# A change to a kernel

A Trainium2 kernel in Tile. Each change is traced through the code before it is run; then its result is given, and at the end why.

## The inputs

From the reference program:

~~~python
D_MODEL = 1024
BATCH = 1
SEQ = 1024
DEPTH = 1
DEC_BATCH = 1
DEC_SEQ = 32
PAST_LEN = 256
CHUNK = 64
N_HEADS = 8
HEAD_DIM = 64
SB_WIDTH = N_HEADS * HEAD_DIM
CONV_WIDTH = 512
CONV_K = 3
PLE_DIM = 256
D_FF = 4 * D_MODEL
Q_BLOCK = 128
EPS = 1e-6
SPLITS = tuple(int(s) for s in np.cumsum([SB_WIDTH, SB_WIDTH, SB_WIDTH, CONV_WIDTH, CONV_WIDTH, CONV_WIDTH, D_MODEL]))
N_PROJ = 3 * SB_WIDTH + 3 * CONV_WIDTH + 2 * D_MODEL
kernel_name = "stick_breaking_shortconv_griffin_step"
_drawn_inputs = setup_inputs
def setup_inputs(seed: int = 0) -> dict:
    key = jax.random.key(seed)
    ks = jax.random.split(key, 24)
    f32 = jnp.float32
    n = lambda k, shape, s: jax.random.normal(k, shape, f32) * s
    return {
        "x_prompt": n(ks[0], (BATCH, SEQ, D_MODEL), 1.0),
        "x_sample": n(ks[1], (DEC_BATCH, DEC_SEQ, D_MODEL), 1.0),
        "p_prompt": n(ks[2], (DEPTH, BATCH, SEQ, PLE_DIM), 1.0),
        "p_sample": n(ks[3], (DEPTH, DEC_BATCH, DEC_SEQ, PLE_DIM), 1.0),
        "cache_k": n(ks[4], (DEPTH, DEC_BATCH, PAST_LEN, N_HEADS, HEAD_DIM), 1.0),
        "cache_v": n(ks[5], (DEPTH, DEC_BATCH, PAST_LEN, N_HEADS, HEAD_DIM), 1.0),
        "cache_conv": n(ks[6], (DEPTH, DEC_BATCH, CONV_K - 1, CONV_WIDTH), 1.0),
        "g_mix": 1.0 + n(ks[7], (DEPTH, D_MODEL), 0.02),
        "w_in": n(ks[8], (DEPTH, D_MODEL, N_PROJ), D_MODEL ** -0.5),
        "conv_w": n(ks[9], (DEPTH, CONV_K, CONV_WIDTH), CONV_K ** -0.5),
        "w_attn_out": n(ks[10], (DEPTH, SB_WIDTH, D_MODEL), SB_WIDTH ** -0.5),
        "w_conv_out": n(ks[11], (DEPTH, CONV_WIDTH, D_MODEL), CONV_WIDTH ** -0.5),
        "w_o": n(ks[12], (DEPTH, D_MODEL, D_MODEL), D_MODEL ** -0.5),
        "g_ffn": 1.0 + n(ks[13], (DEPTH, D_MODEL), 0.02),
        "w_up": n(ks[14], (DEPTH, D_MODEL, D_FF), D_MODEL ** -0.5),
        "w_down": n(ks[15], (DEPTH, D_FF, D_MODEL), D_FF ** -0.5),
        "g_ple": 1.0 + n(ks[16], (DEPTH, D_MODEL), 0.02),
        "w_ple_gate": n(ks[17], (DEPTH, D_MODEL, D_MODEL), D_MODEL ** -0.5),
        "w_ple": n(ks[18], (DEPTH, PLE_DIM, D_MODEL), PLE_DIM ** -0.5),
        "g_final": 1.0 + n(ks[19], (D_MODEL,), 0.02),
    }
def setup_inputs(seed=0):
    import zlib
    import numpy as np
    out = dict(_drawn_inputs(seed))
    spreads = {}
    factors = {'g_ffn': 3.448, 'g_ple': 8.0, 'g_final': 2.839}
    for name, (base, spread) in spreads.items():
        noise = np.random.default_rng([zlib.crc32(name.encode()), seed]).standard_normal(out[name].shape)
        drawn = base * np.exp(spread * noise) if base else spread * noise
        out[name] = __import__('jax').numpy.asarray(drawn.astype(out[name].dtype))
    for name, factor in factors.items():
        out[name] = (out[name] * factor).astype(out[name].dtype)
    return out
~~~

## The kernel

This version passes the check below. Parts that the changes do not touch are left out, as marked.

~~~python
from contextlib import ExitStack
from functools import partial
import concourse.bass as bass
import concourse.tile as tile
from concourse import mybir
from concourse.masks import make_identity
from concourse._compat import with_exitstack
F32 = mybir.dt.float32
F32R = mybir.dt.float32r
AF = mybir.ActivationFunctionType
ALU = mybir.AluOpType
PSUM = bass.MemoryType.PSUM
P = 128
D = 1024
KD = D // P
SEQ = 1024
DEC = 32
T = SEQ + DEC
TT = T // 3
NTT = 3
PAST = 256
NH = 8
HD = 64
SB = 512
CW = 512
PLE = 256
DFF = 4096
NSET_ = DFF // (2 * P)
EPS = 1e-6
HALVES = ("B11", "B21", "B22", "T1", "T2", "T3", "T4")
NBUF = 34
RB = 4
# ... lines 33 to 41 stand in the diff
ORDER = "LSAFBFG"
START = 2.5
MM = {mybir.EngineType.Activation, mybir.EngineType.PE, mybir.EngineType.DVE, mybir.EngineType.Pool}
@with_exitstack
def tile_step(
    ctx: ExitStack,
    tc: tile.TileContext,
    xf, xr_, pT, ckT, cache_v, vecs,
    w_in, w_attn_out, w_conv_out, w_o, w_up, w_down, w_ple_gate, w_ple,
    y_main, y_last, k_out, v_out, v_sample, conv_out,
):
    nc = tc.nc
    cpool = ctx.enter_context(tc.tile_pool(name="cpool", bufs=1))
    bpool = ctx.enter_context(tc.tile_pool(name="bpool", bufs=NBUF))
    wraw = ctx.enter_context(tc.tile_pool(name="wraw", bufs=RB))
    wsp = ctx.enter_context(tc.tile_pool(name="wsp", bufs=2))
    dpool = ctx.enter_context(tc.tile_pool(name="dpool", bufs=1, space=bass.MemoryType.DRAM))
    def blk(name, dt=F32, shape=None):
        return bpool.tile(shape or [P, T], dt, tag="B", name=name)
    ts = [slice(t * TT, (t + 1) * TT) for t in range(NTT)]
    ident = cpool.tile([P, P], F32, name="ident")
    make_identity(nc, ident)
    ones = cpool.tile([P, P], F32, name="ones")
    nc.vector.memset(ones, 1.0)
    eps_t = cpool.tile([P, 1], F32, name="eps_t")
    nc.vector.memset(eps_t, EPS)
    keep = cpool.tile([P, DEC], F32, name="keep")
    drop = cpool.tile([P, DEC], F32, name="drop")
    for m_, a_, b_ in ((keep, 1.0, 0.0), (drop, 0.0, 1.0)):
        nc.gpsimd.memset(m_, a_)
        for p_ in range(4):
            r_ = m_[32 * p_ : 32 * p_ + 32, :]
            nc.gpsimd.affine_select(
                r_, r_, pattern=[[-1, DEC]], compare_op=ALU.is_gt, fill=b_, base=0, channel_multiplier=1
            )
    vecT = cpool.tile([P, 52], F32, name="vecT")
    nc.scalar.dma_start(vecT, vecs)
    gmix, gffn, gple, gfin = (vecT[:, 8 * j : 8 * j + 8] for j in range(4))
    cwT = vecT[:, 32:44]
    ccT = vecT[:, 44:52]
    def raw_w(w, n, kb, name):
        raw = wraw.tile([P, kb, P], F32, tag="raw", name=f"raw_{name}")
        nc.sync.dma_start(raw, w[n])
        return raw
    def load_w(w, n, kb, name, raw=None):
# ... lines 87 to 91 left out
        nc.vector.tensor_tensor(lo, raw, hi.bitcast(F32), op=ALU.subtract)
        return hi, lo
    def gemm(ps, w, c0, xh, xl, cols, order=None):
# ... lines 95 to 98 left out
            nc.tensor.matmul(ps, wh, xh[k][:, cols], start=(k == order[0]), stop=False)
            nc.tensor.matmul(ps, wh, xl[k][:, cols], start=False, stop=False)
            nc.tensor.matmul(ps, wl, xh[k][:, cols], start=False, stop=(k == order[-1]))
    def split(src, name):
        h = blk(f"{name}h", F32R)
        l = blk(f"{name}l", F32R)
        nc.scalar.copy(h, src)
        nc.vector.tensor_tensor(l, src, h.bitcast(F32), op=ALU.subtract)
        return h, l
    TH = T // 2
    TQ = TH // 2
    halves = [slice(0, TH), slice(TH, T)]
    quarters = [slice(t * TQ, (t + 1) * TQ) for t in range(4)]
    oper = {k: [None] * 4 for k in ("B11", "B12", "B21", "B22", "T1", "T2", "T3", "T4")}
    add, sub = ALU.add, ALU.subtract
    dve, pool = nc.vector.tensor_tensor, nc.gpsimd.tensor_tensor
    raws, ws, side = {}, {}, []
    wpool, pools, turn = [None], [], [0]
    spare_ps = []
    def group(name, n=TT):
        if spare_ps:
            return spare_ps.pop(0)[:, :n]
        p_ = pools[turn[0] % len(pools)]
        turn[0] += 1
        return p_.tile([P, 384], F32, tag="g", name=name)[:, :n]
    def operand(k, j):
        oper[k][j] = d = blk(f"{k}_{j}", F32R, [P, 2, TH])
        return d
    def mix(out, a, g, b, op):
        nc.vector.scalar_tensor_tensor(out, a, g, b, op0=ALU.mult, op1=op)
    def part_t(k, j, src):
        d = operand(k, j)
        nc.scalar.copy(d[:, 0, :], src)
        dve(d[:, 1, :], src, d[:, 0, :].bitcast(F32), op=sub)
    def half_w(src, name):
        h = wpool[0].tile([P, 4, P], F32R, tag="sh", name=f"sh{name}", bufs=SHB)
        nc.scalar.copy(h, src)
        l = wpool[0].tile([P, 4, P], F32R, tag="sl", name=f"sl{name}", bufs=SHB)
        dve(l, src, h.bitcast(F32), op=sub)
        return h, l
    def even_odd(w):
        return [tuple(x[:, i::2, :] for x in w) for i in range(2)]
    def fetch_pair(s_, w, n):
        raws[s_] = [raw_w(w, i, KD, f"{s_}_{i - n}") for i in (n, n + 1)]
# ... lines 143 to 151 stand in the diff
            w.update(zip(("A11", "A12"), even_odd(load_w(None, 0, KD, f"{s_}", raw=r1))))
# ... lines 153 to 162 stand in the diff
            if g is not first or s_ not in held_p:
                steps.setdefault(n, []).append(g)
        for n in range(max(at) + 1):
            for f in steps.get(n, ()):
                f()
            yield
    held_p, c11 = {}, {}
    early_raw, early_w = {}, {}
    def early_fetch(s_, w, n):
        early_raw[s_] = raw_w(w, n, KD, f"e{s_}")
    def early_split(s_):
        early_w[s_] = even_odd(load_w(None, 0, KD, f"e{s_}", raw=early_raw.pop(s_)))
    def early_first(s_, t):
        p_ = early_ps[s_, t] = products(f"e{s_}_{t}", ((early_w[s_][0], "B11"),), quarters[t])
        nc.scalar.copy(held_p[s_][:, quarters[t]], p_)
    def early_second(s_, t):
        p_ = early_ps.pop((s_, t))
        products("", ((early_w[s_][1], "B21"),), quarters[t], p_)
        return p_
    early_ps = {}
    def products(name, terms, c, p_=None, ks=range(4), first=None, last=True):
        new = p_ is None if first is None else first
        if p_ is None:
            p_ = group(f"ps_{name}", TQ)
        n = 0
        for (wh, wl), b in terms:
            for k in ks:
                o, z = oper[b][k], last and n == len(ks) * len(terms) - 1
                on = dict(skip_group_check=not (new and last))
                nc.tensor.matmul(p_, wh[:, k, :], o[:, 0, c], start=new and n == 0, stop=False, **on)
                nc.tensor.matmul(p_, wh[:, k, :], o[:, 1, c], start=False, stop=False, **on)
                nc.tensor.matmul(p_, wl[:, k, :], o[:, 0, c], start=False, stop=z, **on)
                n += 1
        return p_
    def seven(s_, m1, m2, last, after=None):
        after = after or {}
        w = ws.pop(s_)
        u2, s5 = ([wpool[0].tile([P, TQ], F32, tag=k, name=f"{k}_{s_}{t}") for t in range(2)] for k in ("u2", "s5"))
        q = [(t, quarters[t], quarters[2 + t]) for t in range(2)]
        x, z = [None] * 2, [None] * 2
        def product(a, b, t, on=None):
            return products(f"{a}{s_}_{t}", ((w[a], b),), quarters[t], on)
        def done(k):
            after.get(k, int)()
        if s_ in held_p:
# ... lines 208 to 212 left out
            for t, a, b in q:
                x[t] = product("S2", "T2", t)
                nc.scalar.copy(u2[t], x[t])
                dve(s5[t], s5[t], p1[t], op=sub)
                yield
        else:
# ... lines 219 to 231 left out
            for t, a, b in q:
                dve(m1[:, a], product("A12", "B21", t), p1[t], op=add)
                yield
            done("11")
        for t, a, b in q:
            product("S3", "T3", t, x[t])
            if s_ in held_p:
                dve(u2[t], u2[t], p1[t], op=add)
            dve(m2[:, b], x[t], s5[t], op=sub)
            yield
        done("22")
        for t, a, b in q:
            product("S4", "B22", t, z[t])
            dve(m1[:, b], u2[t], z[t], op=sub)
            yield
        done("12")
        for t, a, b in q:
            product("A22", "T4", t, x[t])
            if s_ in held_p:
                dve(m2[:, a], x[t], p1[t], op=add)
                last(m2, a)
            else:
                last(m2, a, x[t])
            yield
            if t == 0:
                done("near")
        held_p.pop(s_, None)
        done("21")
    def after(n, *gens):
        for _ in range(n):
            yield
        for g in gens:
            yield from g
    def call(f, *a):
        f(*a)
        yield
    def run(body):
        for _ in body:
            for g in list(side):
                if next(g, g) is g:
                    side.remove(g)
# ... lines 273 to 309 left out
    def parts_x(h, c, fs=(0, 2, 4, 6, 1, 3, 5, 7)):
        for f in fs:
# ... lines 312 to 316 left out
            mix(d[:, 1, c], src, g, d[:, 0, c].bitcast(F32), sub)
    def sums_x():
        x = [dict(x11=xw[0][j][:, 0, :], x21=xw[0][j][:, 1, :], x12=xw[1][j][:, 0, :], x22=xw[1][j][:, 1, :]) for j in range(4)]
        g = [(gmix[:, 2 * j : 2 * j + 1], gmix[:, 2 * j + 1 : 2 * j + 2]) for j in range(4)]
        def scaled_t3(j):
            nc.scalar.activation(x[j]["x12"], x[j]["x12"], AF.Copy, scale=g[j][0])
            mix(x[j]["x22"], x[j]["x22"], g[j][1], x[j]["x12"], sub)
        def t1(j):
            mix(x[j]["x12"], x[j]["x11"], g[j][0], x[j]["x12"], sub)
        def t2(j):
            mix(x[j]["x11"], x[j]["x11"], g[j][0], x[j]["x22"], add)
        def t4(j):
            mix(x[j]["x21"], x[j]["x21"], g[j][1], x[j]["x11"], sub)
# ... lines 330 to 335 left out
        near, far = (0, 1), (2, 3)
        each(scaled_t3, near)
# ... lines 338 to 341 left out
        for k in ("T1", "T3"):
            parts(k, near)
# ... lines 344 to 347 left out
        yield
        yield
        parts("T2", near)
        each(t4, near)
        yield
        parts("T2", far)
        each(t4, far)
        for i in range(3):
            load_rows(i)
        yield
        parts("T4", near)
        yield
        parts("T4", far)
    def spread(r9, dst, q0):
        w = min(3 * P, T - q0 * P)
        pr = tps.tile([P, 512], F32, tag="tp", name="pr")
        for i in range(q0, q0 + 3):
            n = P if i < 8 else DEC
            dg = cpool.tile([P, P], F32, tag="dg", name="dg", bufs=3)
            nc.vector.tensor_scalar(dg, ident, r9[:, i : i + 1], None, op0=ALU.mult)
            nc.tensor.matmul(pr[:, (i - q0) * P : (i - q0) * P + n], ones, dg[:, :n], start=True, stop=True)
        if dst is not None:
            nc.scalar.copy(dst[:, q0 * P : q0 * P + w], pr[:, :w])
        return pr[:, :w]
    def stats_x():
        nc.vector.memset(ssq, 1.0)
        for i in range(9):
            n = P if i < 8 else DEC
            r = rows[i % 3][:n, :]
            nc.scalar.activation(r, r, AF.Square, accum_out=ssq[:n, i : i + 1])
            if i < 6:
                load_rows(i + 3)
            for _ in range(3 if i in (2, 5) else 1):
                yield
        nc.scalar.activation(rst, ssq, AF.Sqrt, bias=eps_t, scale=1.0 / D)
        nc.vector.reciprocal(rst, rst)
        for _ in range(3):
            yield
        for q0 in (0, 3, 6):
            spread(rst, rs, q0)
    gd = dpool.tile([16, P, T], F32, name="gd")
    NSET = DFF // (2 * P)
    NCH = 2
    NP_ = NSET // NCH
    md_ = {(k, c): dpool.tile([NP_, P, T // 2], F32, name=f"md{k}{c}") for k in HALVES for c in range(NCH)}
    def md(k, s_):
        return md_[k, s_ // NP_][s_ % NP_]
    xd = dpool.tile([KD, P, T], F32, name="xd")
    xe = dpool.tile([KD, P, T], F32, name="xe")
    td = [dpool.tile([KD // 2, P, T // 2], F32, name=f"td{k}") for k in range(4)]
    qd = dpool.tile([4, P, 2, SEQ], F32, name="qd")
    kd = dpool.tile([4, 2, P, SEQ], F32, name="kd")
    vd = dpool.tile([4, 2, P, 8 * P], F32, name="vd")
    cvd = dpool.tile([4, 2, P, T], F32, name="cvd")
    ed = dpool.tile([KD, P, T], F32, name="ed")
    oT = []
    ch, cl = [], []
    st, cst = {}, {}
    qsT, ksT, vsT = ([cpool.tile(sh, F32, name=f"{nm}s{p}") for p in range(4)] for nm, sh in (("q", [P, DEC]), ("k", [P, DEC]), ("v", [P, P])))
    for p_ in range(4):
        nc.gpsimd.memset(vsT[p_], 0.0)
    vlast = cpool.tile([64, 4, 2, 4], F32, name="vlast")
    def feed(units):
        got = {}
        def fetch(upto):
            for i in range(len(units)):
                if i <= upto and i not in got:
                    got[i] = units[i][0]()
        fetch(1)
        w = units[0][1](got[0])
        yield
        for i, (_, _, body, (at, ahead), then) in enumerate(units):
            it, n, last = body(w), 0, i + 1 == len(units)
            while True:
                if n == at:
                    fetch(i + ahead)
                if n == then and not last:
                    w = units[i + 1][1](got[i + 1])
                size = next(it, it)
                if size is it:
                    break
                n += 1
                yield size
    def scaled(m, by=None):
        if by is None:
            dve(m, m, rs, op=ALU.mult)
        else:
            nc.vector.scalar_tensor_tensor(m, m, by, rs, op0=ALU.mult, op1=ALU.mult)
    def keys_or_queries(nm, p, m):
        scaled(m, HD**-0.5 if nm == "q" else None)
        yield
        yield
        d = [qd[p, :, i, :] if nm == "q" else kd[p, i] for i in range(2)]
# ... lines 441 to 444 left out
        if nm == "k":
            nc.sync.dma_start(k_out[p], m)
            for _ in range(4):
# ... lines 448 to 450 left out
        dve(l.bitcast(F32R), l, h.bitcast(F32), op=sub)
        nc.sync.dma_start(d[1], l)
        yield
    def values(p, m):
        scaled(m)
        for _ in range(3):
# ... lines 457 to 460 left out
        dve(dv[:, 1:], m[:, : SEQ - 1], m[:, 1:SEQ], op=sub)
# ... lines 462 to 470 left out
        for q0 in (0, 4):
            pt = tps.tile([P, 4, P], F32, tag="tp", name=f"pt_v{p}_{q0}")
            for i in range(4):
                nc.tensor.transpose(pt[:, i, :], dv[:, (q0 + i) * P : (q0 + i + 1) * P], ident)
            for j in range(2):
                h, src = vs[j][:, q0 : q0 + 4, 0:64], pt[:, :, 64 * j : 64 * j + 64]
                nc.scalar.copy(h, src)
                dve(vs[j][:, q0 : q0 + 4, 64:128], src, h.bitcast(F32), op=sub)
# ... lines 479 to 481 left out
    def conv_in(nb, m):
# ... lines 483 to 488 left out
        nc.sync.dma_start(conv_out[nb, 1], u[:, T - 2 :])
# ... lines 490 to 498 left out
        mix(y[:, 1:], u[:, : T - 1], w1, y[:, 1:], add)
        nc.vector.tensor_scalar(s, e[:, 0:2], w0, None, op0=ALU.mult)
        mix(s, e[:, 1:3], w1, s, add)
        yield
        mix(y[:, 2:], u[:, : T - 2], w0, y[:, 2:], add)
        mix(y[:, SEQ : SEQ + 2], e[:, 2:4], w2, s, add)
        yield
    def conv_gate(nb, m):
# ... lines 507 to 509 left out
        for _ in range(3):
# ... lines 511 to 515 left out
        dve(m.bitcast(F32R), m, h.bitcast(F32), op=sub)
# ... lines 517 to 525 left out
    def follow(nm, n, ms, wait=0):
        gens = []
        for p, m in zip((n, n + 1), ms):
# ... lines 529 to 532 left out
            elif nm == "cc":
                cst["cc", p] = m
                gens.append(call(scaled, m))
            else:
                gens.append({"cx": conv_in, "cb": conv_gate, "g": gate_done}[nm](p, m))
        side.extend([after(wait, gens[0]), after(wait + {"v": 6, "cx": 8, "cb": 7, "g": 3}.get(nm, 1), gens[1])])
    def first_gates():
# ... lines 540 to 548 left out
        for n, (s_, i, t) in enumerate(order):
# ... lines 550 to 564 left out
            if n == 4:
                side.append(sums_x())
            elif n in (6, 7):
                prepare_plain("i1", n - 6)
            elif n == 8:
                fetch_in(2)
                side.append(prepare("i2"))
# ... lines 572 to 574 left out
    def second_parts(a):
# ... lines 576 to 578 left out
        for _ in range(4):
            yield
        for i in range(2):
# ... lines 582 to 584 left out
            mix(d[:, 1, :], r[:, i, :], g, d[:, 0, :].bitcast(F32), sub)
# ... lines 586 to 588 left out
    def gate_group(n, w, sg, t):
        ps, q = group(f"ps_g{n}_{t}", TQ), quarters[t % 2]
# ... lines 591 to 608 left out
    def put(gen, size, count):
        plan.extend([(size, partial(next, gen, None))] * count)
# ... lines 611 to 620 left out
    def plan_gates(ns):
        for n in ns[:-2]:
            i = len(plan)
            hook(i - 32, partial(gate_fetch, n))
            hook(i - 12, partial(gate_split, n))
            for t in range(4):
                put(gate_pieces(n, t), 0.25, 4)
            hook(len(plan), partial(gate_store, n))
        i = len(plan)
        for n in ns[-2:]:
            hook(i - 32, partial(gate_fetch, n))
        hook(i - 12, partial(gate_split, ns[-2]))
        hook(i + 2, partial(gate_split, ns[-1]))
        for c in range(2):
            for j, n in enumerate(ns[-2:]):
                for t in (2 * c, 2 * c + 1):
                    put(gate_pieces(n, t), 0.25, 4)
                    if c:
                        hook(len(plan), partial(p_split, 2 * j + t - 2), partial(conv_part, 2 * j + t - 2))
                if c:
                    hook(len(plan), partial(gate_store, n))
# ... lines 642 to 648 left out
    def p_split(i):
# ... lines 650 to 654 left out
        dve(pl[f][:, c], praw[f][:, c], ph[f][:, c].bitcast(F32), op=sub)
    ew = {}
    def embed_fetch(g):
        raw = ew[g] = wraw.tile([P, 8, P], F32, tag="raw", name=f"raw_pw{g}")
# ... lines 659 to 682 left out
    live = {}
# ... lines 684 to 705 left out
        live[p, j, i] = r, L
# ... lines 707 to 722 left out
    def flip(p, j, i):
        nm = f"{p}{j}{i}"
        r, _ = live.pop((p, j, i))
        c, u = i // 2, i % 2
        if u == 0:
            live["A"] = [[None, None], [None, None]]
            for s_ in range(2):
# ... lines 730 to 732 left out
                for hl in range(2):
                    if nblk == 4:
                        a = blk(f"at{nm}{hl}{s_}", F32R, [P, 4, 256])
                    else:
                        a = apool.tile([P, 2, 256], F32R, tag="A2", name=f"at{nm}{hl}{s_}", bufs=2)
# ... lines 738 to 756 left out
    def gather(p, j, c):
# ... lines 758 to 775 left out
        pending.append(partial(nc.vector.scalar_tensor_tensor, out, av[0:64, :], end, lo, op0=add, op1=add))
# ... lines 777 to 780 left out
    def conv_part(i):
        for j, to in enumerate((ch, cl)):
# ... lines 783 to 785 left out
    full = [slice(0, T)]
# ... lines 787 to 799 left out
    def branch_low(b):
        nm, n = b
        lo = wsp.tile([P, 4, P], F32R, tag="wlo", name=f"wlo_o{nm}{n}")
        dve(lo, fetched[b][0], made[b].bitcast(F32), op=sub)
# ... lines 804 to 815 left out
    def branch_group(b, t):
# ... lines 817 to 819 left out
        made[b, t] = ps = group(f"ps_o{nm}{n}_{t}")
# ... lines 821 to 824 left out
    def merge_add(n, c):
        dve(mg[n][:, c], mg[n][:, c], fetched["a", n][1][:, c], op=add)
# ... lines 827 to 831 left out
    def merge_low(n, c):
        dve(ml[n][:, c], mg[n][:, c], mh[n][:, c].bitcast(F32), op=sub)
# ... lines 834 to 839 left out
    def conv_low(n):
        w = cw[n]
        dve(w[:, 1], fetched["c", n][0], w[:, 0].bitcast(F32), op=sub)
# ... lines 843 to 845 left out
    def conv_pieces(n):
        w = cw.pop(n)
        for c in ts:
            ps = group(f"ps_oc{n}_{c.start}")
# ... lines 850 to 856 left out
    def plan_rest():
# ... lines 858 to 861 left out
        hook(i0 - 40, partial(embed_fetch, 0), partial(embed_fetch, 1))
        hook(i0 - 6, partial(embed_split, 0))
        hook(i0 + 2, partial(embed_split, 1))
        while ne < e_ or nc_ < c_:
# ... lines 866 to 868 left out
            else:
                n = nc_ // 12
                if nc_ % 12 == 0:
                    i = len(plan)
                    hook(i - 28, partial(branch_fetch, ("c", n)))
                    hook(i - 9, partial(conv_high, n))
                    hook(i - 7, partial(conv_low, n))
                    hook(i - 5, partial(conv_gates, n))
                put(cs[n][1], 0.165, 1)
                nc_ += 1
    SEQ_B = [("c", CFILL)]
# ... lines 880 to 889 left out
    def branches():
        seq = SEQ_B
        for i, b in enumerate(seq):
            prev, nxt = seq[i - 1] if i else None, seq[i + 1] if i + 1 < len(seq) else None
            if i + 2 < len(seq):
                branch_fetch(seq[i + 2])
            else:
                wo_fetch(i + 2 - len(seq))
# ... lines 898 to 943 left out
    total = sum(size for size, _ in plan)
# ... lines 945 to 965 left out
    with tc.manual_schedule(engines=MM):
        nc.scalar.preload_act_table_set("sqrt_and_others")
        run(first_gates())
        for s_ in range(2, len(SETS)):
            nm, n = SETS[s_]
            if s_ == 2:
                side.append(after(1, stats_x()))
            elif s_ == 4:
                nc.scalar.preload_act_table_set("sigmoid_and_others")
            if s_ + 1 < len(SETS):
                side.append(prepare(f"i{s_ + 1}", AT_IN))
            else:
                side.extend([after(4, second_parts(0)), after(6, second_parts(1)), after(4, call(hooks_to, -20)), after(10, call(hooks_to, 0))])
            if s_ + 2 < len(SETS):
                side.append(after(5, call(fetch_in, s_ + 2)))
            m = blk(f"m1_i{s_}"), blk(f"m2_i{s_}")
            run(seven(f"i{s_}", *m, copy_of))
# ... lines 983 to 989 left out
        while side:
# ... lines 991 to 1000 left out
    def samples():
# ... lines 1002 to 1008 left out
        s, r = blk("ss", F32, [P, 2, LK]), blk("sr", F32, [P, 2, LK])
# ... lines 1010 to 1019 left out
        for j in range(2):
            pt = turned([P, 4, P], f"pas{j}")
            for a, (s0, n) in enumerate(((0, P), (P, P), (PAST, DEC))):
                nc.tensor.transpose(pt[:n, a, :], s[:, j, s0 : s0 + n], ident)
            at = blk(f"ats{j}", F32, [P, 3, P])
            nc.gpsimd.memset(at[:, 2, :], 0.0)
            nc.scalar.copy(at[:, 0:2, :], pt[:, 0:2, :])
            nc.scalar.copy(at[:DEC, 2, :], pt[:DEC, 2, :])
            ats.append(at)
# ... lines 1029 to 1045 left out
    splits = {}
    for p in range(3):
        for i in range(4):
            splits.setdefault(LAST - 21 + 4 * p + i, []).append((p, slice(264 * i, 264 * i + 264)))
    def spare(n):
        scan, turn, held, new = blocks_at(n - 1), blocks_at(n - 2), blocks_at(n - 3), blocks_at(n)
# ... lines 1052 to 1055 left out
        u += 0.42 * len(splits.get(n - 1, ()))
        return u / 2.93
    def shares():
        base = [spare(n) + 0.25 * (n < 2) for n in range(LAST + 2)]
        lo, hi = -2.0, 2.0
        for _ in range(50):
# ... lines 1062 to 1072 left out
    def split_high(p, c):
# ... lines 1074 to 1077 left out
        split_low.append(partial(dve, ol[p][:, c], oT[p][:, c], oh[p][:, c].bitcast(F32), op=sub))
    with tc.manual_schedule(engines=MM):
        queries(0, 0, 0)
        queries(0, 0, 1)
        for i, m in enumerate(last_m[1]):
            nc.sync.dma_start(gd[last_m[0] + i], m)
        for n in range(LAST + 3):
# ... lines 1085 to 1089 left out
            if n < LAST:
                i = steps[n][2]
                if i % 2 == 0 and n + 4 < LAST:
                    p_, j_, i_ = steps[n + 4]
                    queries(p_, j_, i_ // 2)
                if i == 2 and n + 8 < LAST:
                    keys_values(*steps[n + 8][:2])
            for op in ORDER:
# ... lines 1098 to 1109 left out
                elif op == "F" and n < LAST + 2:
                    done_f += 1
                    fill(share[n] + (share[n + 1] - share[n]) * done_f / nf)
                    if done_f == 1 and n in SAMPLE_AT:
                        next(sample, None)
                elif op == "G" and n >= 3 and steps[n - 3][2] % 2 == 1:
                    p, j, i_ = steps[n - 3]
                    gather(p, j, i_ // 2)
                elif op in "AB" and 2 <= n <= LAST + 1:
                    if op == "A":
                        parts = flip(*steps[n - 2])
                    next(parts, None)
            for p, c in splits.get(n, ()):
# ... lines 1123 to 1130 left out
        split_high(3, slice(768, T))
# ... lines 1132 to 1135 left out
    fpool = wpool[0] = c_mlp.enter_context(tc.tile_pool(name="fpool", bufs=2))
    pools[:] = [gps, gps2, gps2]
    turn[0] = 0
    def row_rms(src, r9, blocks, name, square=False):
        ps = tps.tile([P, 512], F32, tag="tp", name=f"ps_{name}")
        for i in blocks:
            m = P if i < 8 else DEC
            nc.tensor.matmul(ps[:m, i : i + 1], src[:, i * P : i * P + m], ones[:, 0:1], start=True, stop=True)
        b0, b1 = blocks[0], min(8, blocks[-1] + 1)
        for m, a, b in ((P, b0, b1), (DEC, 8, blocks[-1] + 1)):
            if a >= b:
                continue
            if square:
                nc.vector.tensor_scalar(r9[:m, a:b], ps[:m, a:b], 1.0 / D, EPS, op0=ALU.mult, op1=ALU.add)
# ... lines 1150 to 1159 left out
    ssq1 = blk("ssq1")
# ... lines 1161 to 1169 left out
    def sums(j, e, o):
# ... lines 1171 to 1176 left out
        mix(t2, x22, go, t1, ALU.add)
# ... lines 1178 to 1181 left out
    def fetch_t(j, pair):
# ... lines 1183 to 1186 left out
        raw_t[j].update({f"T{2 * pair + i + 1}": t_[:, i, :] for i in range(2)})
    def part_raw(k, j):
        part_t(k, j, raw_t[j][k])
    def fetch_up(s_):
# ... lines 1191 to 1202 left out
    def wo_low(n):
        raw, hi = wo[n]
        lo = wsp.tile([P, KD, P], F32R, tag="wlo", name=f"wlo_wo{n}")
        dve(lo, raw, hi.bitcast(F32), op=sub)
        wo[n] = hi, lo
    def wo_group(n, t, ks, ps=None):
        if ps is None:
            ps = wo[n, t] = group(f"ps_wo{n}_{t}")
# ... lines 1211 to 1215 left out
    def wo_post(n, t):
        dve(xs[n][:, ts[t]], wo.pop((n, t)), xs[n][:, ts[t]], op=add)
    def wo_after(n):
        x1.append(xs[n])
        nc.sync.dma_start(xd[n], xs[n])
        operands(n)
        q = ssq1 if n == 0 else blk(f"sq{n}")
        nc.scalar.square(q, xs[n])
        if n:
            (dve if n == KD - 1 else pool)(ssq1, ssq1, q, op=add)
    def wo_sums(n):
        if n % 2 and n < KD - 1:
            for k, src in sums(n // 2, x1[n - 1], x1[n]).items():
                nc.sync.dma_start(td["T1 T2 T3 T4".split().index(k)][n // 2], src)
    def output_projection():
        for n in range(KD):
            if n + 2 < KD:
                wo_fetch(n + 2)
            else:
                early_up(n + 2 - KD)
            if n + 1 < KD:
                wo_high(n + 1)
            else:
                early_split("u0")
            if n == 0:
                branch_post(("a", KD - 1), 2)
                for t in range(NTT):
                    wo_group(0, t, range(KD - 1))
                merge_add(KD - 1, ts[2])
                merge_high(KD - 1, ts[2])
                merge_low(KD - 1, ts[2])
                wo_low(1)
                for t in range(NTT):
                    wo_group(0, t, [KD - 1], wo[0, t])
                    wo_post(0, t)
                continue
            wo_group(n, 0, range(KD))
            if n > 1:
                wo_post(n - 1, 2)
            if n + 1 < KD:
                wo_low(n + 1)
            wo_after(n - 1)
            wo_group(n, 1, range(KD))
            wo_post(n, 0)
            wo_sums(n - 1)
# ... lines 1261 to 1266 stand in the diff
        rs2 = blk("rs2")
        for c in ts:
            ps = tps.tile([P, 512], F32, tag="tp", name=f"ps_ms{c.start}")[:, :TT]
            nc.tensor.matmul(ps, ones, ssq1[:, c], start=True, stop=True)
            nc.vector.tensor_scalar(rs2[:, c], ps, 1.0 / D, EPS, op0=ALU.mult, op1=ALU.add)
            yield
            yield
        for i in range(0, T, 132):
            nc.vector.reciprocal(rs2[:, i : i + 132], rs2[:, i : i + 132])
            yield
    bh, bl = [None] * KD, [None] * KD
    def relu2(m, c, src=None):
        nc.scalar.activation(m[:, c], m[:, c] if src is None else src, AF.Relu)
    def square(m, c):
        nc.scalar.square(m[:, c], m[:, c])
    def mid_sums(s_, m1, m2):
        a, b = halves
        ta, tb = blk(f"ta{s_}", F32, [P, 2, TH]), blk(f"tb{s_}", F32, [P, 2, TH])
        dve(ta[:, 0, :], m1[:, a], m1[:, b], op=sub)
        nc.sync.dma_start(md("T1", s_), ta[:, 0, :])
        dve(m1[:, b], m2[:, b], m1[:, b], op=sub)
        nc.sync.dma_start(md("T3", s_), m1[:, b])
        dve(ta[:, 1, :], m1[:, b], m1[:, a], op=add)
        nc.sync.dma_start(md("T2", s_), ta[:, 1, :])
        yield
        dve(tb[:, 0, :], m2[:, a], ta[:, 1, :], op=sub)
# ... lines 1293 to 1299 stand in the diff
                if i % 2 == 0:
                    pair, out = (blk(f"{c}{i}", F32, [P, 2, TH]) for c in ("pe", "ce"))
                held_p[s_], c11[i] = pair[:, i % 2, :], out[:, i % 2, :]
            for t in range(2):
                if k == "P":
                    early_first(s_, t)
# ... lines 1306 to 1312 stand in the diff
                nc.scalar.square(c11[i], c11[i])
                nc.sync.dma_start(md("B11", i), c11.pop(i))
    def up_set(s_):
        m1, m2 = blk(f"m1_{s_}"), blk(f"m2_{s_}")
        if s_ < NEARLY:
            nc.sync.dma_start(m1[:, halves[0]], md("B11", s_))
        sums_ = mid_sums(s_, m1, m2)
        def done(m, i, c, key):
            square(m, halves[c])
            nc.sync.dma_start(md(key, s_), m[:, halves[c]])
        def c11():
            relu2(m1, halves[0])
            done(m1, 0, 0, "B11")
        def c22():
            relu2(m2, halves[1])
            done(m2, 1, 1, "B22")
        def c12():
            relu2(m1, halves[1])
# ... lines 1331 to 1338 stand in the diff
    )
    ND = NCH * 7 * 4
    dws, opd, mraw, sw, dt_ = {}, {}, {}, {}, {}
    def unit(u):
        c, r = divmod(u, 28)
        i, n2 = divmod(r, 4)
        return c, i, n2
    def quarter_w(to, a, b, c, n2):
        n = 2 * n2 + a
        nc.sync.dma_start(to, w_down[n, b][:, c * NP_ : (c + 1) * NP_, :])
    def fetch_w(u):
        c, i, n2 = unit(u)
        k = SEVEN[i][0]
        raw = dws[u] = wraw.tile([P, NP_, P], F32, tag="raw", name=f"raw_dn{u}")
        a, b = {"P2": (0, 1), "P5": (1, 1), "P4": (1, 1), "P3": (0, 1)}.get(k, (0, 0))
        quarter_w(raw, a, b, c, n2)
        if k == "P5":
            sw[n2] = swp.tile([P, T], F32, tag="sw", name=f"sw{u}")
            quarter_w(sw[n2][:, : NP_ * P].rearrange("p (k n) -> p k n", n=P), 1, 0, c, n2)
        elif k == "P7":
            dws[u] = raw, wraw.tile([P, NP_, P], F32, tag="raw", name=f"raw_dn{u}b")
            quarter_w(dws[u][1], 1, 0, c, n2)
    def sum_w(u):
        c, i, n2 = unit(u)
        k, raw = SEVEN[i][0], dws[u]
        if k in ("P1", "P4", "P2"):
            return
        s = sw[n2][:, : NP_ * P].rearrange("p (k n) -> p k n", n=P)
        if k == "P7":
            dve(raw[0], raw[0], raw[1], op=sub)
            dws[u] = raw[0]
        elif k == "P3":
            dve(raw, s, raw, op=sub)
        else:
            dve(s, s, raw, op=add if k == "P5" else sub)
            dws[u] = s
    def high_w(u):
        hi = wsp.tile([P, NP_, P], F32R, tag="whi", name=f"whi_dn{u}")
        nc.scalar.copy(hi, dws[u])
        dws[u] = dws[u], hi
    def low_w(u):
        raw, hi = dws[u]
        lo = wsp.tile([P, NP_, P], F32R, tag="wlo", name=f"wlo_dn{u}")
        dve(lo, raw, hi.bitcast(F32), op=sub)
# ... lines 1383 to 1394 left out
    def low_mid(v):
        l = blk(f"fl{v}", F32R, [P, 2, TH])
        dve(l, mraw.pop(v), opd[v].bitcast(F32), op=sub)
# ... lines 1398 to 1406 left out
    def settle(n=1):
        for _ in range(min(n, len(later))):
# ... lines 1409 to 1418 left out
    def into_x(c, n, h, src, e):
        (dve if c == NCH - 1 else pool)(src, src, rs2[:, halves[h]], op=ALU.mult)
        def whole():
            dve(e, e, src, op=add)
            if c < NCH - 1:
                nc.sync.dma_start(xe[n][:, halves[h]], e)
            else:
                q = dp.tile([P, TH], F32, tag="q", name=f"q{n}{h}", bufs=2)
                nc.scalar.square(q, e)
                later.insert(0, partial(squares, n, h, q))
        later.append(whole)
    seen = {}
    def squares(n, h, q):
        if not seen:
            seen["ssq2"] = blk("ssq2")
        s2 = seen["ssq2"][:, halves[h]]
        if h in seen:
            dve(s2, s2, q, op=add)
        else:
            nc.vector.tensor_copy(s2, q)
        seen[h] = True
    def norm_late(n, c):
# ... lines 1441 to 1445 left out
        mix(bl[n][:, c], x_, g, bh[n][:, c].bitcast(F32), sub)
    def down_unit(u):
# ... lines 1448 to 1452 left out
        ends = {"P2": (0, 0), "P7": (1, 1), "P4": (1, 0), "P3": (0, 1)}.get(k)
        if ends:
            n, h = 2 * n2 + ends[0], ends[1]
# ... lines 1456 to 1462 left out
        for t in range(2):
            ps = group(f"ps_dn{u}_{t}", TQ)
# ... lines 1465 to 1472 left out
            elif k in ("P2", "P6"):
                dve(d[:, q], ps, held("b1", n2)[:, q], op=add)
            elif k == "P7":
                b6 = held("b6", n2)[:, q]
                dve(d[:, q], ps, held("b5", n2)[:, q], op=add)
                dve(b6, ps, b6, op=add)
            elif k == "P4":
                dve(d[:, q], ps, d[:, q], op=add)
            else:
                dve(d[:, q], d[:, q], ps, op=sub)
            yield
        if k == "P6":
            b5 = held("b5", n2)
            later.append(partial(dve, b5, d, b5, op=sub))
        if ends:
            into_x(c, n, h, d, e)
    tt = [slice(0, 384), slice(384, 768), slice(768, T)]
    PASSES = ((0, 1, 2, 3, 4, 5, 6, 7), (6, 7, 0, 1, 2, 3, 4, 5), (4, 5, 1, 2, 3, 0, 6, 7))
    todo = [(t, n) for t, ns in enumerate(PASSES) for n in ns]
# ... lines 1492 to 1498 left out
    LW = T - 2 * 3 * P
# ... lines 1500 to 1514 left out
    def ple_low(i):
        hi, lo = pws[SPLITS[i][1]]
        dve(lo, praws.pop(i), hi.bitcast(F32), op=sub)
    def embedding(u):
        if u < len(todo):
            t, n = todo[u]
            e = ems[u] = swp.tile([P, T], F32, tag="sw", name=f"em{u}")
# ... lines 1522 to 1534 left out
    def post_b(u):
# ... lines 1536 to 1538 left out
        pool(xx, xx, g, op=add)
    def post_c(u, by=pool):
# ... lines 1541 to 1544 left out
        else:
            q = tile_g(f"pq{u}", t)
            nc.scalar.square(q, xx)
            by(ssq, ssq, q, op=add)
# ... lines 1549 to 1559 left out
    def everywhere(dst, q0):
        w = min(3 * P, T - q0 * P)
        pr = tps.tile([P, 512], F32, tag="tp", name="pr")
        for i, dg in zip(range(q0, q0 + 3), seen["dg"]):
            n = P if i < 8 else DEC
            nc.tensor.matmul(pr[:, (i - q0) * P : (i - q0) * P + n], ones, dg[:, :n], start=True, stop=True)
        nc.scalar.copy(dst[:, q0 * P : q0 * P + w], pr[:, :w])
    def rows_into(ps, src, first, last):
        for i in range(3):
            nc.tensor.matmul(
                ps[:LB, i : i + 1], src[:, i * LB : (i + 1) * LB], ones[:, 0:1], start=first and i == 0, stop=last and i == 2,
                skip_group_check=True,
            )
    def last_rows(ps):
# ... lines 1574 to 1577 left out
        for i in range(3):
# ... lines 1579 to 1583 left out
            nc.tensor.matmul(pr[:, i * LB : (i + 1) * LB], ones[:LB, :], dg[:LB, :LB], start=True, stop=True)
        return pr
    def busy(n):
        ps = tps.tile([P, 512], F32, tag="tp", name="ps_busy")
        for _ in range(n):
            nc.tensor.matmul(ps[:, :P], ones, ones, start=True, stop=True)
    def finish(u):
# ... lines 1591 to 1599 left out
        dve(xx, xx, g_, op=add)
        q = tile_g("ql", 2)
        dve(q, xx, xx, op=ALU.mult)
        ps = tps.tile([P, 512], F32, tag="tp", name="ps_last")
# ... lines 1604 to 1613 left out
        tiles = {}
        for n0, bs in ((0, (1, 2, 3)), (4, POOL_Y), (3, (0, 6, 7))):
            tiles[n0] = y = blk(f"yl{n0}", F32, [P, 3, LW])
            for j, i in enumerate(bs):
# ... lines 1618 to 1622 left out
                else:
                    nc.vector.scalar_tensor_tensor(o, xi, gfin[:, i : i + 1], pr, op0=ALU.mult, op1=ALU.mult)
        nc.sync.dma_start(y_last[:, 0:3, :], tiles[0])
        nc.sync.dma_start(y_last[:, 3:5, :], tiles[4][:, :2, :])
        nc.scalar.dma_start(y_last[:, 5:7, :], tiles[3][:, :2, :])
        nc.sync.dma_start(y_last[:, 7:8, :], tiles[3][:, 2:, :])
    def ple_step(u, split, more=(), turn_=None):
        embedding(u + 1)
        if split is not None:
            ple_fetch(split + 2)
            ple_high(split)
        gate_of(u)
        if turn_:
            diagonals(*turn_)
        posts = POSTS.get(u, (u - 1,))
        if u < 3:
            posts = ()
        for v in posts:
            post_a(v)
        if split is not None:
            ple_low(split)
        for f in more:
            f()
        for v in posts:
            post_b(v)
        for v in CLOSE.get(u, (u - 2,) if u > 6 else ()):
            post_c(v)
    POSTS = {3: (0,), 4: (1, 2), 5: (3, 4), 6: (5,)}
    CLOSE = {4: (0,), 5: (1, 2), 6: (3, 4), 7: (5,)}
    with tc.manual_schedule(engines=MM):
        branches()
        output_projection()
    with tc.manual_schedule(engines=MM):
        def all_t():
            o, e = x1[-1], x1[-2]
            raw_t[KD // 2 - 1] = sums(KD // 2 - 1, e, o)
            yield
            for i, k in enumerate(("T1", "T2", "T3", "T4")):
                for j in (3, 0, 1, 2):
                    part_raw(k, j)
                    if i == 1 and j < 3:
                        fetch_t(j, 1)
                    yield
        for j in range(KD // 2 - 1):
# ... lines 1667 to 1681 stand in the diff
                side.append(after(8, call(fetch_mids, 4, 6), call(high_w, 0), call(low_w, 0), call(fetch_w, 2)))
            run(up_set(s_))
        while side:
            run(range(1))
        c_mlp.close()
        swp = ctx.enter_context(tc.tile_pool(name="swp", bufs=4))
        c_down = ExitStack()
        dp = c_down.enter_context(tc.tile_pool(name="dp", bufs=1))
        x1 += [None] * KD
        LASTP = ND - 4
        for u in range(ND):
            v = u + 4
            if u + 1 < ND:
                high_w(u + 1)
            else:
                ple_high(0)
            if v < ND:
                high_mid(v)
            if u + 2 < ND:
                sum_w(u + 2)
            if u + 1 < ND:
                low_w(u + 1)
            else:
                ple_low(0)
            body = down_unit(u)
            if u + 3 < ND:
                fetch_w(u + 3)
            else:
                ple_fetch(u + 3 - ND)
            if v + 2 < ND:
                fetch_mid(v + 2)
            if u in (LASTP - 14, LASTP - 12):
                later.append(partial(norm_late, (u - LASTP + 14), halves[0]))
            elif u == LASTP:
                nc.scalar.preload_act_table_set("sqrt_and_others")
                later.extend(partial(norm_late, n, halves[0]) for n in (1, 3, 5, 7, 4))
                seen["rs3"], seen["ssq3"] = blk("rs3"), blk("ssq3")
            settle(1 + (u >= LASTP) + (u >= LASTP + 2))
            next(body)
            if v < ND:
                low_mid(v)
            settle(1 + (u >= LASTP))
            for _ in body:
                pass
# ... lines 1726 to 1733 left out
        ple_step(0, 1, (partial(settle, 2),))
        row_rms(seen["ssq2"], r9, range(3), "n2a")
        ple_step(1, 2, (partial(settle, 9), partial(norm_late, 1, far)), (r9, 0))
        everywhere(seen["rs3"], 0)
        ple_step(2, 3, (partial(norm_late, 3, far), partial(norm_late, 5, far)))
# ... lines 1739 to 1742 left out
        ple_step(3, 4, (partial(norm_late, 7, far), partial(norm_late, 0, far)))
        ple_step(4, 5, (partial(norm_late, 2, far),))
        ple_step(5, 6, (partial(norm_late, 4, far),))
        ple_step(6, 7, (partial(norm_late, 6, far),), (r9, 3))
# ... lines 1747 to 1752 left out
        for u in range(8, 24):
            more = []
            for i in {20: (4,), 21: (5,), 22: (1, 2), 23: (3,)}.get(u, ()):
                xi = x1[i][:, lr]
                more.append(partial(nc.scalar.activation, xi, xi, AF.Copy, scale=gfin[:, i : i + 1]))
            for _ in range(1 if u < 19 else 2):
# ... lines 1759 to 1765 left out
            elif u in (12, 19):
                everywhere(seen["rsf"], 3 * t)
                ys.extend(partial(put_y, n, t) for n in range(KD))
        finish(23)
def kernel(**inputs):
# ... lines 1771 to 1778 left out
    def by_feature(v):
        return v.reshape(-1, P).T
# ... lines 1781 to 1783 left out
    data = {
        "xf": x.T.reshape(KD, P, T),
        "xr_": x,
        "pT": p.T.reshape(2, P, T),
# ... lines 1788 to 1797 left out
    outs = {
        "y_main": (KD, P, 2 * 3 * P),
        "y_last": (P, KD, T - 2 * 3 * P),
        "k_out": (4, P, T),
# ... lines 1802 to 1818 left out
    y = _np.concatenate([o["y_main"].reshape(D, -1), o["y_last"].transpose(1, 0, 2)[[5, 0, 1, 2, 3, 4, 6, 7]].reshape(D, -1)], axis=1).T
    k = o["k_out"].reshape(SB, T).T
    v = o["v_out"].reshape(SB, SEQ).T
# ... lines 1822 to 1829 left out
~~~

## The check

Each version is built for the chip and then run in the instruction-level simulator with its race detector on. The run must end, and the outputs must be finite and agree with the reference within bounds. A version can fail by a data race, a semaphore race, a deadlock, NaN or inf, wrong values, a read of memory that it has not written, or a refusal by the build. The simulator fills memory that was never written with NaN and refuses most reads of bytes that still belong to an earlier tile. Tile gives a tile its slot at its first write; tiles of one tag take their slots in the order in which the code first writes them, while other ready work may be reordered; a deadlock over slots is found when the kernel is built.

## Change 1, to the kernel above

~~~diff
--- before.py
+++ after.py
@@ -33,9 +33,8 @@
 EB = 4
 POOL_Y = (4, 5)
 SHB = 4
-AT1 = (5, 4, 6, 8, 10, 12)
+AT1 = (10, 4, 6, 8, 12, 18)
 NEARLY = 4
-AT2 = (4, 6, 8, 10, 12, 15)
 AT_IN = (4, 8, 10, 12, 14, 18)
 READY = (8, 9, 10, 11, 12, 13)
 CFILL = 4
@@ -143,9 +142,10 @@
     def prepare_plain(s_, i):
         w = load_w(None, 0, KD, f"{s_}_{i}", raw=raws[s_][i])
         ws.setdefault(s_, {}).update(zip(("A21", "A22") if i else ("A11", "A12"), even_odd(w)))
-    def prepare(s_, at=(6, 8, 10, 12, 14, 18)):
+    def prepare(s_, at=(6, 8, 10, 12, 14, 18), by=None):
         r1, r2 = raws.pop(s_)
         a11, a12, a21, a22 = r1[:, 0::2, :], r1[:, 1::2, :], r2[:, 0::2, :], r2[:, 1::2, :]
+        by = by or pool
         s2, s3, s4 = (wpool[0].tile([P, 4, P], F32, tag="s", name=f"s{i}_{s_}", bufs=3) for i in (2, 3, 4))
         w = ws[s_] = {}
         def first():
@@ -153,10 +153,10 @@
         def part(k, src):
             w[k] = half_w(src, f"{k}_{s_}")
         steps = {
-            0: [partial(pool, s3, a11, a21, op=sub)],
-            1: [partial(pool, a21, a21, a22, op=add)],
-            2: [partial(pool, s2, a21, a11, op=sub)],
-            3: [partial(pool, s4, s2, a12, op=sub)],
+            0: [partial(by, s3, a11, a21, op=sub)],
+            1: [partial(by, a21, a21, a22, op=add)],
+            2: [partial(by, s2, a21, a11, op=sub)],
+            3: [partial(by, s4, s2, a12, op=sub)],
         }
         parts = [partial(part, k, x) for k, x in (("S1", a21), ("S2", s2), ("S3", s3), ("S4", s4), ("A22", a22))]
         for n, g in zip(at, [first] + parts):
@@ -1261,6 +1261,7 @@
             wo_group(n, 2, range(KD))
             wo_post(n, 1)
         wo_post(KD - 1, 2)
+        early_split("u1")
         wo_after(KD - 1)
     def mean_squares():
         nonlocal rs2
@@ -1293,7 +1294,7 @@
         nc.sync.dma_start(md("T4", s_), tb[:, 0, :])
     def up_early():
         order = [("P", 0), ("P", 1), ("C", 0), ("C", 1), ("P", 2), ("C", 2), ("P", 3), ("C", 3)]
-        splits = {("P", 0): 1, ("C", 1): 2, ("P", 2): 3}
+        splits = {("C", 0): 2, ("C", 1): 3}
         for k, i in order:
             s_ = f"u{i}"
             if k == "P":
@@ -1306,7 +1307,7 @@
                 else:
                     p_ = early_second(s_, t)
                     relu2(c11[i], quarters[t], p_)
-                if t == 0 and (k, i) in splits:
+                if t == 1 and (k, i) in splits:
                     early_split(f"u{splits[k, i]}")
                 yield
             if k == "C":
@@ -1331,8 +1332,15 @@
             square(m1, halves[1])
         def c21():
             done(m2, 1, 0, "B21")
-            next(sums_, None)
-        return seven(f"u{s_}", m1, m2, relu2, {"11": c11, "22": c22, "12": c12, "near": partial(next, sums_), "21": c21})
+            if s_ < NEARLY:
+                next(sums_)
+                side.append(after(1, sums_))
+            else:
+                next(sums_, None)
+        ends = {"11": c11, "22": c22, "12": c12, "21": c21}
+        if s_ >= NEARLY:
+            ends["near"] = partial(next, sums_)
+        return seven(f"u{s_}", m1, m2, relu2, ends)
     SEVEN = (
         ("P1", "A11", "B11"), ("P2", "A12", "B21"), ("P5", "S1", "T1"), ("P6", "S2", "T2"),
         ("P7", "S3", "T3"), ("P4", "A22", "T4"), ("P3", "S4", "B22"),
@@ -1667,15 +1675,16 @@
             fetch_t(j, 0)
         early_up(2)
         early_up(3)
-        side += [all_t(), after(1, call(fetch_up, 0)), after(3, prepare("u0", AT1)), after(7, call(fetch_up, 1))]
+        seq = [4, 0, 5, 1, 6, 2, 7, 3] + list(range(8, NSET))
+        side += [all_t(), after(1, call(fetch_up, seq[0])), after(3, prepare(f"u{seq[0]}", AT1, dve)), after(7, call(fetch_up, seq[1]))]
         run(up_early())
         x1.clear()
-        side.append(after(14, mean_squares()))
-        for s_ in range(NSET):
-            if s_ + 1 < NSET:
-                side.append(prepare(f"u{s_ + 1}", AT2) if s_ + 1 < NEARLY else prepare(f"u{s_ + 1}"))
-            if s_ + 2 < NSET:
-                side.append(after(5, call(fetch_up, s_ + 2)))
+        side.append(after(110, mean_squares()))
+        for i_, s_ in enumerate(seq):
+            if i_ + 1 < NSET:
+                side.append(prepare(f"u{seq[i_ + 1]}", by=dve if seq[i_ + 1] < NEARLY else None))
+            if i_ + 2 < NSET:
+                side.append(after(5, call(fetch_up, seq[i_ + 2])))
             if s_ == NSET - 1:
                 side.append(after(1, call(fetch_w, 0), call(fetch_mids, 0, 4), call(fetch_w, 1)))
                 side.extend(after(5 + 2 * v, call(high_mid, v), call(low_mid, v)) for v in range(4))
~~~

### Trace

1. The hunks, in order.
- Constants: `AT1` becomes `(10, 4, 6, 8, 12, 18)`; `AT2` is removed.
- `prepare` gains `by`; the four sums `s3`, `a21`, `s2`, `s4` (tag "s", bufs=3, and the raw tile) can run on `dve` instead of `pool`.
- `output_projection`: `early_split("u1")` is added before `wo_after(KD - 1)`; tags "whi"/"wlo" of `wsp` (bufs=2) if `load_w` uses them, tag "raw" (RB=4).
- `up_early`: splits of u2 and u3 move to ("C",0) and ("C",1), at `t == 1`.
- `up_set`: for `s_ < NEARLY` the "near" hook goes; both parts of `mid_sums` start from `c21`.
- Driver: order `seq = [4, 0, 5, 1, 6, 2, 7, 3, 8..15]`; `mean_squares` is delayed from 14 to 110 ticks; tags "B", "raw", "s", "sh", "sl", PSUM "g" and "tp".

2. New operands on VectorE. `dve(s3, a11, a21, op=sub)` reads `r1[:, 0::2, :]` and `r2[:, 0::2, :]`: fp32 SBUF, both from partition 0, the step lies in a free dim. The Trainium skill, "VectorE: DVE Perf Modes", ties the hang to two SBUF inputs that start in different quadrants; these start in the same one. `a21 = a21 + a22` writes exactly its first input; `a22` is the disjoint odd slice. All four are legal, and Tile orders them.

3. Is `early_w["u1"]` written before its read? `early_up(n + 2 - KD)` runs at n=6 and n=7, so raws u0 and u1 are fetched before the new split; `early_split("u0")` runs at n=7. `early_first("u1", t)` comes later in ("P",1). Closed.

4. Slots of the split weights. The tile lines of `load_w` are left out; `wo_low` uses "wlo" of `wsp`, two slots. Written order: wo6, wo7, u0, u1, u2, u3, then u4 from `first`.
- u1 needs wo7's slot; wo7's last matmuls, `wo_group(7, 2, ...)`, are traced before the split.
- u2 needs u0's slot; u0's last reader is `early_second("u0", 1)`, traced just before the split at ("C",0), t=1. It is read at ("P",2), two items later.
- u3 needs u1's slot, free after `early_second("u1", 1)`; read at ("P",3).
The move to `t == 1` is what keeps each write behind the last reader.

5. `up_early` yields 8 × 2 = 16 ticks: P0 1-2, P1 3-4, C0 5-6, C1 7-8, P2 9-10, C2 11-12, P3 13-14, C3 15-16. `after(3, prepare("u4", AT1, dve))` runs step n at tick 4+n. "u4" is not in `held_p`, so `first` runs, at n=10, tick 14. It needs u2's slot, whose last reader is C2 at tick 12. Step 18 (`A22`) falls at tick 22, that is tick 6 of `up_set(4)`. In `seven`, `w = ws.pop(s_)` is the same dict that `part` fills, and `A22` is first read in the last loop, after at least five two-tick loops. The default `at` also ends in 18. S1 at n=4 follows step 1, S2 at n=6, S3 at n=8, S4 at n=12 (tick 16): all precede their products.

6. Tag "raw", four slots. Allocation order: eu2, eu3, u4_0, u4_1 (tick 2), u0_0, u0_1 (tick 8). eu0 and eu1 are now released inside `output_projection`, so u4's pair has slots. u0_0 and u0_1 need eu2 (split at tick 6) and eu3 (split at tick 8, in the body before the side step). `fetch_up(5)` comes at tick 6 of `up_set(4)`: it needs u4_0, last read by `s4` and `first` (tick 14), and u4_1, last read by step 18 at tick 22. Both fall on tick 22; the `prepare` generator stands earlier in `side`, so `A22` is traced first. The DMA is on SyncE and merely waits.

7. Tag "s", bufs=3. `prepare("u0", by=dve)` writes `s3` at tick 1 of `up_set(4)`; u4's S2, S3, S4 were last read at n=6, 8, 12, earlier in the VectorE stream. For later sets: `prepare(X)` starts at tick 1 of the set before X; its S4 split is at n=14, tick 15 after the start. The next `prepare` writes `s4` at n=3 one set later. A held set has loops 11 absent: counting S1, S2, S3, S4, A22 gives about 10 ticks, part of it in lines left out. Then the new `s4` is written at tick 14, before the old S4 split at 15? Allocation order is s3, s2, s4; the old s3 and s2 are freed at n=10 and n=8, ticks 11 and 9, new s3 at tick 11, new s2 at tick 13, new s4 at tick 14. This case arises for X non-held prepared during a held set, followed by `prepare` of a held set on `dve`. But set X itself reads S4 in its sixth loop, and starts at tick 11, so no missing key arises; the slot matters.

8. Following that. X=u5 is prepared during held set 0, of length H. The new `s4` (for u1, `dve`) is traced at tick H+4; u5's S4 split at tick 15. Safe needs H+4 > 15, or equal with the older generator first: H ≥ 11. The removed `AT2` used earlier steps (S4 at 12) and applied only while s_+1 < 4; the old `prepare("u4")` with default `at` ran during held set 3, followed by a `pool` `s4` at H+4, which blocks only GpSimd. With `dve`, a write traced before the S4 split's own `dve(l, src, ...)` waits for a slot that only a later VectorE instruction frees, under `manual_schedule`.

9. Counting H. A non-held set has seven products × 2 = 14 ticks; `first` at n=6 and S1 at n=8 fit before it. A held set omits A11·B11 and A12·B21, leaving S1, S2, S3, S4, A22: 10 ticks. Lines 208 to 212 are left out; five lines hold the S1 loop with one yield per t. So H=10. `first` for u5 at n=6 is in time; S1 (n=8) and S2 (n=10, tick 11) are: set 5 begins with A11 or S1, both ready.

10. Ticks with H=10, counted from the start of set 0. u5's parts: S2 at tick 11, S3 at 13, S4 at 15 (`at` = first 6, S1 8, S2 10, S3 12, S4 14). This corrects step 7: s2 is freed at tick 11, s3 at 13, s4 at 15. `prepare("u1", by=dve)` writes `s3` at tick 11, after u5's S2 split in the older generator: slot free. It writes `s2` at tick 13, after the S3 split: free. It writes `s4` at tick 14, when the slots hold u1's s3, u1's s2 and u5's s4. u5's s4 is released only after `dve(l, src, h...)` at tick 15, which stands behind the blocked write in the VectorE order. u1's s3 and s2 are freed still later. That is a cycle on one engine.

11. Remaining places. `after(110, mean_squares())` ends near tick 125 of 4×10 + 12×14 = 208, before `into_x` reads `rs2`; `ssq1` holds a "B" slot longer. For held sets, `mid_sums` runs after `done(m2, ..., "B21")`, so `m2[:, a]` is squared first; `m1[:, halves[0]]` arrives by DMA from `md("B11", s_)`, written at ("C", i). Four `held_p` tiles live longer, adding pressure on NBUF=34, a total that cannot be formed from the printed lines.

12. Weighing. The slot cycle on tag "s" at set 5, `s4` of u1 against the S4 split of u5, follows from H=10 and the fixed VectorE order. It depends on the unseen yields in lines 208 to 212: one more tick there would remove it. Met at build time, it precedes any simulated fault; pressure on "B" would also show as a deadlock. The forecast is a deadlock found by the build.

Verdict before the run: it deadlocks (chance of passing: 36 in 100).

### Result

The version deadlocked.

~~~text
DeadlockException: Deadlock detected!
Tile raw_u6_1_10313 (needed by I-10314, InstDMACopy from kernel.py::83) is waiting for a slot of tag 'raw' of pool 'wraw' (bufs=4); all of that tag's slots are held by raw_u1_0_10119, raw_u1_1_10121, raw_u5_1_9871, raw_u6_0_10311.
Tile s4_u1_10228 (needed by I-10280, InstTensorTensor from kernel.py::167) is waiting for a slot of tag 's' of pool 'fpool' (bufs=3); all of that tag's slots are held by s2_u1_10226, s3_u1_10227, s4_u5_10038.
If the tiles on a line above must be live at the same time, raise bufs= for their tag or give some of them another tag.
  line 1824, in kernel: with _tile.TileContext(nc) as tc:
~~~

## Trying a fix

Step 10 found this: `s4_u1` waits at tick 14 while `s2_u1`, `s3_u1` and `s4_u5` fill tag 's', the last released by a split at tick 15. The blocked `raw_u6_1` follows from it. Restoring `AT2` for preparations started during held sets puts that split at tick 13.

~~~diff
--- before.py
+++ after.py
@@ -36,4 +36,5 @@
 AT1 = (10, 4, 6, 8, 12, 18)
 NEARLY = 4
+AT2 = (4, 6, 8, 10, 12, 15)
 AT_IN = (4, 8, 10, 12, 14, 18)
 READY = (8, 9, 10, 11, 12, 13)
@@ -1683,5 +1684,6 @@
         for i_, s_ in enumerate(seq):
             if i_ + 1 < NSET:
-                side.append(prepare(f"u{seq[i_ + 1]}", by=dve if seq[i_ + 1] < NEARLY else None))
+                at_ = {"at": AT2} if s_ < NEARLY else {}
+                side.append(prepare(f"u{seq[i_ + 1]}", by=dve if seq[i_ + 1] < NEARLY else None, **at_))
             if i_ + 2 < NSET:
                 side.append(after(5, call(fetch_up, seq[i_ + 2])))
~~~

With ten-tick held sets, u5's S2, S3 and S4 splits fall at ticks 9, 11 and 13, ahead of u1's writes at 11, 13 and 14. Its A22 split moves from 19 to 16, traced before the fetch of u6 in that tick. The "sh" slots it needs are likely free by then. The same holds for u6, u7 and u8. The main risk is a hidden shortage of "B" blocks, from the late `mid_sums` and `mean_squares`; a pass is more likely than not. Chance of passing: 72 in 100.

The patched version passed the check.

The pass confirms that the earlier S4 split frees the slot and that no "B" shortage or other fault was hidden; the patched version was not run on a chip. The patch cures the fault for the check. It gives up only the removal of `AT2`, which served u1 to u3 before the change and now serves u5 to u8 instead; all six steps of those preparations come earlier, not the S4 split alone. The forecast's "sh" slots and the ten-tick sets rest partly on left-out lines, and no hunk was tested alone.

## Why change 1 failed

The rule comes from the description of the check and from the code: a tile gets its slot at its first write, and `manual_schedule` keeps the order of each engine that it lists. Before the change, only u4's preparation had this late split during a held set, set 3, and the next set's `s4` ran on `pool`, so VectorE could go on and free the slot.

On a chip. The build stops while the instructions are being ordered, so no program exists and nothing reaches a chip.

The trace in hindsight. The forecast was right, and step 10 decided it. Step 7 is false in "the old s3 and s2 are freed at n=10 and n=8, ticks 11 and 9": `s2` is freed at n=10, tick 11, and `s3` at n=12, tick 13. Step 10 corrected this. Step 11 is false in "Four `held_p` tiles": the four entries are halves of two "pe" tiles, `pair[:, i % 2, :]`, so they hold two "B" slots.

Step 9's H=10 and step 4's weight tags rested on left-out lines. The message fits only H=10: at 9, `s2_u1` would not yet have found a slot; at 11, `s4_u1` would find one. Step 6 followed 'raw' only as far as u5's fetch.

The pressure on "B" feared in step 11 did not show: the patched version passed with `mean_squares` still at `after(110, ...)` and `mid_sums` still started from `c21`.

To carry over. When a tile's first write moves to another engine under a fixed instruction order, or the order of pipelined sets changes, count by tick whether the tag has a free slot at that write. If the slot is freed only by a later instruction on the same engine, or by one that waits for such an instruction, the build deadlocks.
